# A change to a kernel

A Trainium2 kernel in Tile for eight cores. Each change is traced through the code before it is run; then its result is given, and at the end why.

## The inputs

From the reference program:

~~~python
D_MODEL = 1024
BATCH = 1
SEQ = 1024
DEPTH = 2
N_MIXERS = 2
N_LAYERS_A = (DEPTH + N_MIXERS - 1) // N_MIXERS
N_LAYERS_B = DEPTH // N_MIXERS
LRU_WIDTH = D_MODEL
LRU_HEADS = 4
LRU_HEAD_DIM = LRU_WIDTH // LRU_HEADS
CONV_WIDTH = 4
LRU_C = 8.0
MIN_RAD = 0.9
MAX_RAD = 0.999
POOL_WINDOWS = (2, 4, 8, 16)
POOL_GROUPS = len(POOL_WINDOWS)
POOL_GROUP_DIM = D_MODEL // POOL_GROUPS
D_FF = 4 * D_MODEL
N_MOD = 6
EPS = 1e-6
kernel_name = "hybrid_rglru_multiscale_pool_adaln"
_drawn_inputs = setup_float32
def setup_float32(seed: int = 0) -> dict:
    key = jax.random.key(0)
    ks = jax.random.split(key, 26)
    f32 = jnp.float32
    nrm = lambda k, shape, s: (jax.random.normal(k, shape, f32) * s)
    d, w, hd, na, nb = D_MODEL, LRU_WIDTH, LRU_HEAD_DIM, N_LAYERS_A, N_LAYERS_B
    rad = jnp.sqrt(jax.random.uniform(ks[15], (na, w), f32, MIN_RAD ** 2, MAX_RAD ** 2))
    return {
        "x": nrm(ks[0], (BATCH, SEQ, d), 1.0),
        "c": nrm(ks[1], (BATCH, d), 1.0),
        "w_mod": nrm(ks[2], (DEPTH, d, N_MOD * d), 0.5 * d ** -0.5),
        "b_mod": nrm(ks[3], (DEPTH, N_MOD * d), 0.02),
        "norm_mix_g": 1.0 + nrm(ks[4], (DEPTH, d), 0.05),
        "norm_ffn_g": 1.0 + nrm(ks[5], (DEPTH, d), 0.05),
        "lru_w_y": nrm(ks[6], (na, d, w), d ** -0.5),
        "lru_b_y": nrm(ks[7], (na, w), 0.02),
        "lru_w_in": nrm(ks[8], (na, d, w), d ** -0.5),
        "lru_b_in": nrm(ks[9], (na, w), 0.02),
        "lru_conv_w": nrm(ks[10], (na, CONV_WIDTH, w), CONV_WIDTH ** -0.5),
        "lru_conv_b": nrm(ks[11], (na, w), 0.02),
        "lru_w_a": nrm(ks[12], (na, LRU_HEADS, hd, hd), hd ** -0.5),
        "lru_b_a": nrm(ks[13], (na, LRU_HEADS, hd), 0.02),
        "lru_w_x": nrm(ks[14], (na, LRU_HEADS, hd, hd), hd ** -0.5),
        "lru_b_x": nrm(ks[16], (na, LRU_HEADS, hd), 0.02),
        "lru_lambda": jnp.log(rad) - jnp.log1p(-rad),
        "lru_w_out": nrm(ks[17], (na, w, d), w ** -0.5),
        "lru_b_out": nrm(ks[18], (na, d), 0.02),
        "pool_w": nrm(ks[19], (nb, POOL_GROUPS, POOL_GROUP_DIM, POOL_GROUP_DIM), POOL_GROUP_DIM ** -0.5),
        "pool_scale": 1.0 + nrm(ks[20], (nb, d), 0.1),
        "ffn_w1": nrm(ks[21], (DEPTH, d, D_FF), d ** -0.5),
        "ffn_w2": nrm(ks[22], (DEPTH, D_FF, d), D_FF ** -0.5),
        "final_norm_g": 1.0 + nrm(ks[23], (d,), 0.05),
    }
def setup_float32(seed=0):
    import zlib
    import numpy as np
    out = dict(_drawn_inputs(seed))
    spreads = {}
    factors = {'norm_mix_g': 3.223,
     'lru_b_y': 8.0,
     'lru_b_in': 5.359,
     'lru_conv_b': 5.288,
     'lru_b_a': 8.0,
     'lru_b_x': 8.0,
     'lru_b_out': 8.0,
     'norm_ffn_g': 3.31,
     'pool_scale': 3.232}
    for name, (base, spread) in spreads.items():
        noise = np.random.default_rng([zlib.crc32(name.encode()), seed]).standard_normal(out[name].shape)
        drawn = base * np.exp(spread * noise) if base else spread * noise
        out[name] = __import__('jax').numpy.asarray(drawn.astype(out[name].dtype))
    for name, factor in factors.items():
        out[name] = (out[name] * factor).astype(out[name].dtype)
    return out
def setup_inputs():
    return {k: jnp.asarray(v).astype(jnp.bfloat16) for k, v in setup_float32(0).items()}
~~~

## The kernel

This version passes the check below. Parts that the changes do not touch are left out, as marked.

~~~python
import numpy as np
import ml_dtypes
from concourse import mybir
import concourse.bass as bass
from concourse.libnrt import get_dma_mask_from_physical, logical_to_physical_core_id, PhysicalAddress
F32 = mybir.dt.float32
BF = mybir.dt.bfloat16
ALU = mybir.AluOpType
ACT = mybir.ActivationFunctionType
EPS = 1e-6
WINS = (2, 4, 8, 16)
def input_shard_spec():
# ... lines 13 to 22 left out
def _tables():
# ... lines 24 to 31 left out
    for r in range(8):
# ... lines 33 to 39 left out
        for g, w in enumerate(WINS):
# ... lines 41 to 43 left out
            else:
                first[r, :, g, :16] = band[:, g, :16]
                tt = np.arange(16)[:, None] - 16
                first[r, :16, g, 16:] = ((tt > th - w)) / float(w)
    return cst, band.astype(ml_dtypes.bfloat16), first.astype(ml_dtypes.bfloat16)
def kernel(tc, ins, outs):
    nc = tc.nc
    out = outs[0]
    POOL = mybir.EngineType.Pool
# ... lines 53 to 57 left out
    pid = nc.sync.partition_id()
    gpid = nc.gpsimd.partition_id()
    from contextlib import ExitStack
    es = ExitStack()
    with es:
        cp = es.enter_context(tc.sbuf_pool(name="cp", bufs=1))
        wp = es.enter_context(tc.sbuf_pool(name="wp", bufs=3))
# ... lines 65 to 68 left out
        V, S, G, PE = nc.vector, nc.scalar, nc.gpsimd, nc.tensor
        def mm(name="mm"):
            return pp.tile([128, 512], F32, name=name, tag="mm")
        def sm(name="sm"):
            return ps.tile([128, 512], F32, name=name, tag="sm")
        def T(shape, dt, name, tag=None):
            return cp.tile(shape, dt, name=name, tag=tag or name)
        SYNC = mybir.DependencyInfo(mybir.DependencyClass.Sync, mybir.DependencyReason.DATA)
        issued = []
        pace = [4]
        def load(dst, src):
            i = nc.sync.dma_start(out=dst, in_=src)
            if len(issued) >= pace[0]:
                tc.add_manual_dep(i.ins, issued[-pace[0]], SYNC, reason="load pacing")
            issued.append(i.ins.name)
            return i
        def load_split(dst, src, n):
            k = dst.shape[1] // n
            for i in range(n):
                load(dst[:, i * k:(i + 1) * k], src[:, i * k:(i + 1) * k])
        rows1 = T([8, 256], F32, "rows1")
# ... lines 90 to 96 stand in the diff
                        pattern=[[-1, 128]], channel_multiplier=1)
        dum = T([128, 1], F32, "dum")
        V.memset(dum[:], 1.0)
        ones = T([128, 128], BF, "ones")
        V.memset(ones[:], 1.0)
        def table(func):
            S.activation(dum[:], dum[:], func)
        lamr = T([4, 128], BF, "lamr")
        S.dma_start(out=lamr[:], in_=ins["lru_lambda"].rearrange("l (t p) -> (l t) p", p=128))
        crow = T([8, 128], BF, "crow")
        nc.sync.dma_start(out=crow[:], in_=ins["c"][0, :].rearrange("(t p) -> t p", p=128))
        wm1 = T([128, 8, 256], BF, "wm1")
        wmv = ins["w_mod"].rearrange("l (k p) e -> l p k e", p=128)
        for i in range(2):
            load(wm1[:, 4 * i:4 * i + 4, :], wmv[0, :, 4 * i:4 * i + 4, bass.ds(pid * 256, 256)])
        gmr = T([16, 128], BF, "gmr")
        nc.sync.dma_start(out=gmr[:], in_=ins["norm_mix_g"].rearrange("l (t p) -> (l t) p", p=128))
        xtt = T([128, 2, 1024], BF, "xtt")
# ... lines 115 to 125 stand in the diff
        prmB = T([44, 128], BF, "prmB")
        def rows_load(tile, srcs):
            a = 0
            for n, src in srcs:
                G.dma_start(out=tile[a:a + n, :], in_=src)
                a += n
# ... lines 132 to 152 stand in the diff
            w1[l] = wp.tile([128, 8, 2048], BF, name=f"w1_{l}", tag="wff")
# ... lines 154 to 170 stand in the diff
        def warm(n):
            w_ = sm("warm")
# ... lines 173 to 179 stand in the diff
            rows_load(prmA, (
                (4, ins["lru_b_in"].rearrange("l (t p) -> (l t) p", p=128)),
                (16, ins["lru_conv_w"].rearrange("l k (t p) -> (l k t) p", p=128)),
                (4, ins["lru_conv_b"].rearrange("l (t p) -> (l t) p", p=128)),
            ))
            epst = T([128, 1], F32, "epst")
            V.memset(epst[:], EPS)
            table(ACT.Tanh)
            cth = T([8, 128], F32, "cth")
            S.activation(cth[:], crow[:], ACT.Tanh, scale=0.5)
            la = T([4, 128], F32, "la")
            cs = T([8, 128], F32, "cs")
# ... lines 192 to 204 left out
            m1ps = sm("m1ps")
# ... lines 206 to 210 left out
            V.tensor_scalar(lw[:], le[:], 1.0, 1.0, ALU.add, ALU.subtract)
            lz = T([4, 128], F32, "lz")
            V.tensor_scalar(lz[:], lw[:], 0.0, None, ALU.is_equal)
            V.tensor_tensor(lw[:], lw[:], lz[:], ALU.add)
            V.reciprocal(lw[:], lw[:])
            V.tensor_tensor(lw[:], lw[:], le[:], ALU.mult)
            V.tensor_tensor(ll[:], ll[:], lz[:], ALU.add)
            ss = [T([128, 1], F32, f"ss{i}") for i in range(3)]
            rs = [T([128, 1], F32, f"rs{i}") for i in range(3)]
# ... lines 220 to 226 stand in the diff
                (4, ins["lru_b_a"].rearrange("l h (t p) -> (l h t) p", p=128)),
                (4, ins["lru_b_x"].rearrange("l h (t p) -> (l h t) p", p=128)),
                (4, ins["lru_b_y"].rearrange("l (t p) -> (l t) p", p=128)),
                (16, ins["norm_ffn_g"].rearrange("l (t p) -> (l t) p", p=128)),
                (8, ins["lru_b_out"].rearrange("l (t p) -> (l t) p", p=128)),
                (8, ins["pool_scale"].rearrange("l (t p) -> (l t) p", p=128)),
            ))
            htx = mm("htx")
# ... lines 235 to 248 left out
            xTb = T([128, 8, 256], BF, "xTb")
# ... lines 250 to 294 left out
            hT = T([128, 8, 260], BF, "hT")
# ... lines 296 to 324 left out
            ygp = []
            def wy_mm(f):
                p_ = mm("yg")
# ... lines 328 to 332 left out
            PB = T([128, 44], F32, "PB")
# ... lines 334 to 341 left out
            def conv(f):
                p_ = sm("cv")
# ... lines 344 to 352 left out
            av = thr
            tl = T([128, 4, 256], F32, "tl")
            uu = thi
            snd = T([128, 8], F32, "snd")
            def gate(f):
                hh, jt = f // 2, f % 2
                p_ = mm("gate")
                for g, w in enumerate((wa, wx)):
                    for it in range(2):
                        PE.matmul(p_[:, g * 256:g * 256 + 256], lhsT=w[:, 2 * hh + it, jt * 128:(jt + 1) * 128],
# ... lines 363 to 368 stand in the diff
                hs_ = slice(2 * hh, 2 * hh + 2)
                S.activation(tl[:, hs_, :], thr[:, hs_, :], ACT.Tanh, scale=-0.5)
                S.activation(av[:, hs_, :], thr[:, hs_, :], ACT.Exp)
            def head_u(hh):
                hs_ = slice(2 * hh, 2 * hh + 2)
                V.scalar_tensor_tensor(out=uu[:, hs_, :], in0=av[:, hs_, :], scalar=1.0, in1=uu[:, hs_, :], op0=ALU.add, op1=ALU.mult)
            for f in range(3):
# ... lines 376 to 390 stand in the diff
                mp = sm("mp")
                for q in range(n):
                    for k in range(8):
                        PE.matmul(mp[:, q:q + 1], lhsT=wmm[:, k, (q0 + q) * 128:(q0 + q + 1) * 128], rhs=condT[:, k:k + 1], start=k == 0, stop=k == 7)
                return mp
            def mod_rows(q0, n, bias, rows, sem, mp):
# ... lines 397 to 402 stand in the diff
                PE.transpose(mt[0:n, 0:128], ms[:], idf[:])
                mr = T([n, 128], F32, f"mr{q0}")
                V.tensor_tensor(mr[:], mt[0:n, 0:128], bias[:], ALU.add)
                inc = cc.remote_dma_broadcast_einops(rows[:], mr[:], remote_sem=sem, repeat="R q p -> S (R q) p")
                cc.wait_inc(sem, inc, acquire=[rows[:]])
            for hh in range(2):
                S.activation(tl[:, 2 * hh:2 * hh + 2, :], tl[:, 2 * hh:2 * hh + 2, :], ACT.Sqrt)
            mod_rows(0, 4, bm2, rows2, sems[2], mod_mm(0, 4))
            warm(46)
            head_u(1)
            G.tensor_tensor(uu[:, 1, :], uu[:, 1, :], tl[:, 1, :], ALU.mult)
            G.tensor_tensor(uu[:, 3, :], uu[:, 3, :], tl[:, 3, :], ALU.mult)
            V.tensor_tensor(uu[:, 0, :], uu[:, 0, :], tl[:, 0, :], ALU.mult)
            G.tensor_tensor(uu[:, 2, :], uu[:, 2, :], tl[:, 2, :], ALU.mult)
            for f in (0, 1, 3, 2):
                V.tensor_tensor_scan(tl[:, f, :], av[:, f, :], uu[:, f, :], 0.0, ALU.mult, ALU.add)
            V.tensor_copy(snd[:, 4:8].unsqueeze(2), tl[:, :, 255:256])
# ... lines 420 to 431 stand in the diff
            zh = T([16, 1024], BF, "zh")
            ev = T([128, 8, 1024], BF, "ev", tag="ev")
            mp2 = sm("mp2")
            PE.transpose(mp2[:, 0:32], rows2[:], idf[0:32, 0:32])
            warm(20)
            mt2 = T([128, 32], F32, "mt2")
            V.tensor_copy(mt2[:], mp2[:, 0:32])
            gtm0, shf0, scf0, gtf0 = (mt2[:, 8 * i:8 * i + 8] for i in range(4))
            Af = [T([128, 8], F32, f"Af{l}") for l in range(2)]
            shb = [T([128, 8], BF, f"shb{l}") for l in range(2)]
            def ffn_mod(l, sc, sh):
                V.scalar_tensor_tensor(out=Af[l][:], in0=sc, scalar=1.0, in1=PB[:, 12 + 8 * l:20 + 8 * l], op0=ALU.add, op1=ALU.mult)
                V.tensor_copy(shb[l][:], sh)
# ... lines 445 to 456 stand in the diff
            def cb(a, b):
                return cst[:, a:b].unsqueeze(1).broadcast_to([128, 4, 8])
            V.tensor_tensor(Am[:], pbv[:, 0:4, :], cb(0, 8), ALU.mult)
            V.tensor_tensor(Am[:], Am[:], cb(8, 16), ALU.add)
            V.tensor_tensor(Em[:], pbv[:, 4:8, :], cb(16, 24), ALU.mult)
            hin = T([128, 4, 8], F32, "hin")
            V.tensor_tensor_scan(hin[:].rearrange("p q r -> p (q r)"), Am[:].rearrange("p q r -> p (q r)"),
# ... lines 464 to 472 stand in the diff
                pa = PhysicalAddress.from_phys(peer)
                mask = get_dma_mask_from_physical(int(arm), peer)
                parts = [(dst, src, mask)]
                if int(arm) == 127:
                    low = mask & -mask
                    while bin(low).count("1") < 8:
                        low |= (mask & ~low) & -(mask & ~low)
                    h_ = dst.shape[0] // 2
                    parts = [(dst[0:h_], src[0:h_], low), (dst[h_:2 * h_], src[h_:2 * h_], mask & ~low)]
                for d_, s_, m_ in parts:
                    cc.remote_dma(d_, s_, remote_sem=sem, pid=pa.pnc, routing_id=pa.rid, dma_engine_mask=m_)
            def pair_send(dst, src, sem):
                for arm in tc.SwitchCoreId([POOL], n=128):
                    sibling(arm, dst, src, sem)
# ... lines 487 to 493 stand in the diff
                    PE.matmul(wps[d // 2][:, (d % 2) * 256:(d % 2) * 256 + 256], lhsT=wout[:, f, d * 128:(d + 1) * 128],
                              rhs=yv[:, f, :], start=(f == 0 and d % 2 == 0), stop=f == 3, skip_group_check=True)
            x1 = T([128, 8, 256], F32, "x1")
# ... lines 497 to 510 stand in the diff
            warm(14)
# ... lines 512 to 526 stand in the diff
                grp = [mm("up") for _ in range(NG)]
                stp = sm("stp")
                def stat(k):
                    PE.matmul(stp[:, 0:256], lhsT=ones[:], rhs=sqb[:, k, :], start=k == 0, stop=k == 7)
                pend = []
                def second():
# ... lines 533 to 539 left out
                def evac(f, p_):
                    S.copy(cv[l][:, f:f + 1], p_[:, 256:257])
                    t_ = rot.tile([128, 256], BF, name="t_", tag="t_", bufs=3)
                    V.scalar_tensor_tensor(out=t_[:], in0=s_[:], scalar=cv[l][:, f:f + 1], in1=p_[:, 0:256], op0=ALU.mult, op1=ALU.add)
                    second()
                    pend.append((f, t_))
                for k in range(8):
                    for f in range(NG):
                        PE.matmul(grp[f][:, 0:257], lhsT=w1[l][:, k, f * 128:(f + 1) * 128], rhs=xA[:, k, 0:257], start=k == 0, stop=k == 7)
                    if k >= 3 and k < 7:
# ... lines 550 to 555 stand in the diff
                    evac(f, grp[f])
                for f in range(NG, 16):
                    p_ = mm("up2")
                    for k in range(8):
                        PE.matmul(p_[:, 0:257], lhsT=w1[l][:, k, f * 128:(f + 1) * 128], rhs=xA[:, k, 0:257], start=k == 0, stop=k == 7)
                    evac(f, p_)
# ... lines 562 to 564 left out
                return mse
        gbc = T([128, 1024], BF, "gbc", tag="xh")
        bandG = T([128, 4, 256], BF, "bandG", tag="xn1")
        bandA = T([128, 4, 256], BF, "bandA", tag="xn2")
        bfx = T([128, 4, 32], BF, "bfx")
        wpl = T([128, 8, 256], BF, "wpl")
        load(gbc[:], ins["final_norm_g"][:].partition_broadcast(128))
# ... lines 572 to 587 stand in the diff
            mt3 = T([128, 48], F32, "mt3")
            shm1, scm1, gtm1, shf1, scf1, gtf1 = (mt3[:, 8 * i:8 * i + 8] for i in range(6))
            A1 = T([128, 8], F32, "A1")
            gs1 = T([128, 8], F32, "gs1")
            wpA = wpl
            g_hi = T([48, 128], BF, "g_hi", tag="prmB")
            g_lo = T([48, 128], BF, "g_lo", tag="prmA")
            def layer1_mod(f):
                if f == 6:
                    mod_rows(4, 6, bm3, rows3, cc.sems[18], mp1)
                if f != 13:
                    return
                mp3 = sm("mp3")
                PE.transpose(mp3[:, 0:48], rows3[:], idf[0:48, 0:48])
                V.tensor_copy(mt3[:], mp3[:, 0:48])
                ffn_mod(1, scf1, shf1)
                V.tensor_copy(g_hi[:], rows3[:])
                V.tensor_tensor(g_lo[:], rows3[:], g_hi[:], ALU.subtract)
                V.scalar_tensor_tensor(out=A1[:], in0=scm1, scalar=1.0, in1=gm[:, 8:16], op0=ALU.add, op1=ALU.mult)
                V.tensor_tensor(gs1[:], gtm1, PB[:, 36:44], ALU.mult)
# ... lines 608 to 614 stand in the diff
            xb2 = T([128, 8, 256], BF, "xb2", tag="dg")
            x2 = x1
            def arrive(ds):
                for d in ds:
                    V.tensor_tensor(xb2[:, d, :], x1[:, d, :], qr_f[:, d, :], ALU.add)
                    S.activation(sqb[:, d, :], xb2[:, d, :], ACT.Square)
            def arrive2(ds):
                for d in ds:
                    V.tensor_tensor(x2[:, d, :], x1[:, d, :], qr_f[:, d, :], ALU.add)
            pieces = ((0, 1), (2, 3), (4, 5), (6,), (7,))
            for i, ds in enumerate(pieces):
                p_ = mm("dn")
                for a, d in enumerate(ds):
                    for f in range(16):
                        PE.matmul(p_[:, a * 256:a * 256 + 256], lhsT=w2[0][:, f, d * 128:(d + 1) * 128],
                                  rhs=us[:, f, :], start=f == 0, stop=f == 15)
                sl = slice(ds[0], ds[-1] + 1)
                for a, d in enumerate(ds):
                    V.scalar_tensor_tensor(out=qf[:, d, :], in0=p_[:, a * 256:a * 256 + 256], scalar=gtf0[:, d:d + 1], in1=r2[:], op0=ALU.mult, op1=ALU.mult)
                pair_send(qr_f[:, sl, :], qf[:, sl, :], sf[i])
                for d in ds:
                    (V if i > 2 else G).tensor_tensor(x1[:, d, :], x1[:, d, :], qf[:, d, :], ALU.add)
                if i < 2:
# ... lines 638 to 645 stand in the diff
            zps = [[mm("z") for _ in range(2)] for _ in range(2)]
            def zmm(g):
                for tt in range(2):
                    for i in range(2):
                        PE.matmul(zps[tt][g // 2][:, (g % 2) * 256:(g % 2) * 256 + 256], lhsT=xb2[:, 2 * g + i, tt * 128:(tt + 1) * 128],
# ... lines 651 to 653 left out
            def sstm(ds):
# ... lines 655 to 663 left out
            gtb = T([128, 1024], F32, "gtb", tag="tl")
            for half in range(2):
                gp = mm("gp")
                for t in range(4):
                    R = 40 + 4 * half + t
                    for i, part in enumerate((g_hi, g_lo)):
                        PE.matmul(gp[:, t * 128:(t + 1) * 128], lhsT=idb[0:48, R:R + 1].broadcast_to([48, 128]), rhs=part[:], start=i == 0, stop=i == 1)
                gps.append(gp)
            rst = T([128, 2], F32, "rst")
            V.tensor_scalar(rst[:], sst[:, 0:2], 1.0 / 1024, EPS, ALU.mult, ALU.add)
# ... lines 674 to 684 stand in the diff
            for arm in tc.SwitchCoreId([POOL], n=128):
                r = arm.logical % 8
                tgt = logical_to_physical_core_id(arm.logical - r + (r + 2) % 8, arm.node_id_4)
                pa = PhysicalAddress.from_phys(tgt)
                cc.remote_dma(zh[:], zs[1][112:128, :], remote_sem=sz, pid=pa.pnc, routing_id=pa.rid,
                              dma_engine_mask=get_dma_mask_from_physical(int(arm), tgt))
                src = logical_to_physical_core_id(arm.logical - r + (r + 6) % 8, arm.node_id_4)
# ... lines 692 to 726 stand in the diff
            def token_major(f):
# ... lines 728 to 737 stand in the diff
                    tt = f - 9
                    tp = sm("tp")
                    tpb = tp[:].bitcast(BF)
                    for d in range(8):
                        PE.transpose(tpb[:, d * 128:(d + 1) * 128], x3b[:, d, tt * 128:(tt + 1) * 128], idb[:])
                    S.copy(xtm[:, tt, :], tpb[:])
            ffn_up(1, token_major)
            q1 = T([128, 2, 1024], BF, "q1", tag="hT")
            x4 = [T([128, 1024], F32, "x4a", tag="xTb"), T([128, 1024], F32, "x4b", tag="dg")]
            fo = T([128, 2, 1024], BF, "fo", tag="xtt")
# ... lines 748 to 774 stand in the diff
                S.activation(fo[:, tt, 0:512], x4[tt][:, 0:512], ACT.Copy, scale=fr[:, tt:tt + 1])
                V.scalar_tensor_tensor(out=fo[:, tt, 512:1024], in0=x4[tt][:, 512:1024], scalar=fr[:, tt:tt + 1], in1=gbc[:, 512:1024], op0=ALU.mult, op1=ALU.mult)
                for arm in tc.SwitchCoreId([POOL], n=128):
                    r = arm.logical % 8
                    phys = [logical_to_physical_core_id(arm.logical - r + q, arm.node_id_4) for q in range(8)]
                    pa = PhysicalAddress.from_phys(phys[0])
                    j, h = r // 2, r % 2
                    pr = slice(64 * h, 64 * h + 64)
                    if r:
                        cc.remote_dma(ev[pr, 2 * j + tt, :], fo[pr, tt, :], remote_sem=sg[4 * tt + j], pid=pa.pnc, routing_id=pa.rid,
                                      dma_engine_mask=get_dma_mask_from_physical(int(arm), phys[0]))
                    else:
# ... lines 787 to 793 stand in the diff
~~~

## The check

Each version is built for the chip and then run in the instruction-level simulator with its race detector on. The run must end, and the outputs must be finite and agree with the reference within bounds. A version can fail by a data race, a semaphore race, a deadlock, NaN or inf, wrong values, a read of memory that it has not written, or a refusal by the build. The simulator fills memory that was never written with NaN and refuses most reads of bytes that still belong to an earlier tile. Tile gives a tile its slot at its first write; tiles of one tag take their slots in the order in which the code first writes them, while other ready work may be reordered; a deadlock over slots is found when the kernel is built.

## Change 1, to the kernel above

~~~diff
--- before.py
+++ after.py
@@ -90,7 +90,7 @@
         rows2 = T([32, 128], F32, "rows2")
         rows3 = T([48, 128], F32, "rows3")
         pfx = T([64, 128], F32, "pfx")
-        qr_m = T([128, 8, 256], BF, "qr_m")
+        qr_m = [T([128, 4, 256], BF, f"qr_m{i}") for i in range(2)]
         idf = T([128, 128], F32, "idf")
         G.memset(idf[:], 0.0)
         G.affine_select(out=idf[:], in_=idf[:], compare_op=ALU.not_equal, fill=1.0, base=0,
@@ -115,11 +115,11 @@
         xt = [xtt[:, i] for i in range(2)]
         xh = T([4, 1024], BF, "xh")
         gbase = (gpid // 2) * 256
+        bm1 = T([1, 256], BF, "bm1")
+        G.dma_start(out=bm1[:], in_=ins["b_mod"][0:1, bass.ds(gpid * 256, 256)])
         for i in range(2):
             G.dma_start(out=xt[i], in_=ins["x"][0, bass.ds(gbase + i * 128, 128), :])
         G.dma_start(out=xh[:], in_=ins["x"][0, bass.ds((gbase + 1020) % 1024, 4), :])
-        bm1 = T([1, 256], BF, "bm1")
-        nc.sync.dma_start(out=bm1[:], in_=ins["b_mod"][0:1, bass.ds(pid * 256, 256)])
         cst = T([128, 32], F32, "cst")
         nc.sync.dma_start(out=cst[:], in_=cst_d[bass.ds(pid, 1), :, :].rearrange("r p c -> (r p) c"))
         prmA = T([24, 128], BF, "prmA")
@@ -132,21 +132,8 @@
         wyin = T([128, 2, 8, 512], BF, "wyin", tag="ev")
         win = wyin[:, 0]
         wy = wyin[:, 1]
-        load_split(win, ins["lru_w_in"][0].rearrange("(k p) f -> p k f", p=128), 4)
-        wax = T([128, 2, 4, 256], BF, "wax")
-        wa, wx = wax[:, 0], wax[:, 1]
-        load(wa, ins["lru_w_a"][0].rearrange("h (i p) j -> p (h i) j", p=128))
-        load(wx, ins["lru_w_x"][0].rearrange("h (i p) j -> p (h i) j", p=128))
-        load_split(wy, ins["lru_w_y"][0].rearrange("(k p) f -> p k f", p=128), 4)
-        wmm = wp.tile([128, 8, 1280], BF, name="wmm", tag="wff")
-        for i in range(4):
-            load(wmm[:, 2 * i:2 * i + 2, 0:512], wmv[0, :, 2 * i:2 * i + 2, bass.ds(pid * 512 + 2048, 512)])
-        bm2 = T([4, 128], BF, "bm2")
-        bm3 = T([6, 128], BF, "bm3")
-        nc.sync.dma_start(out=bm2[:], in_=ins["b_mod"][0, bass.ds(pid * 512 + 2048, 512)].rearrange("(q p) -> q p", p=128))
-        nc.sync.dma_start(out=bm3[:], in_=ins["b_mod"][1, bass.ds(pid * 768, 768)].rearrange("(q p) -> q p", p=128))
-        wout = T([128, 4, 1024], BF, "wout")
-        load_split(wout, ins["lru_w_out"][0].rearrange("(k p) f -> p k f", p=128), 4)
+        winv = ins["lru_w_in"][0].rearrange("(k p) f -> p k f", p=128)
+        load(win[:, 0:2], winv[:, 0:2])
         w1 = [None, None]
         w2 = [None, None]
         def load_w1(l):
@@ -154,17 +141,13 @@
             v = ins["ffn_w1"][l].rearrange("(k p) f -> p k f", p=128)
             for hf in range(2):
                 for i in range(8):
-                    if l == 1 and hf == 0 and i == 1:
-                        pace[0] = 4
                     load(w1[l][:, i, hf * 1024:(hf + 1) * 1024], v[:, i, hf * 1024:(hf + 1) * 1024])
-        def load_w2(l):
-            w2[l] = wp.tile([128, 16, 1024], BF, name=f"w2_{l}", tag="wff")
-            load_split(w2[l], ins["ffn_w2"][l].rearrange("(k p) f -> p k f", p=128), 16)
-        pace[0] = 3
-        load_w1(0)
-        for i in range(8):
-            load(wmm[:, i, 512:1280], wmv[1, :, i, bass.ds(pid * 768, 768)])
-        load_w2(0)
+        def load_w2(l, lo, hi):
+            if lo == 0:
+                w2[l] = wp.tile([128, 16, 1024], BF, name=f"w2_{l}", tag="wff")
+            v = ins["ffn_w2"][l].rearrange("(k p) f -> p k f", p=128)
+            for i in range(lo, hi):
+                load(w2[l][:, i:i + 1], v[:, i:i + 1])
         idb = T([128, 128], BF, "idb")
         V.tensor_copy(idb[:], idf[:])
         wps0 = [None]
@@ -173,7 +156,7 @@
             for i in range(n):
                 PE.matmul(w_[:, 0:128], lhsT=ones[:], rhs=ones[:], start=True, stop=True)
         with tc.collective(replica_groups=[list(range(8))],
-                           shared_outs=[rows1[:], rows2[:], pfx[:], qr_m[:]],
+                           shared_outs=[rows1[:], rows2[:], pfx[:], qr_m[0][:], qr_m[1][:]],
                            sems=5) as cc0:
             cc = cc0
             sems = list(cc.sems)
@@ -220,7 +203,33 @@
             junk0 = T([128, 1024], BF, "junk0", tag="gl")
             junk1 = T([128, 1024], BF, "junk1", tag="xc")
             mrow = T([1, 256], F32, "mrow")
-            V.tensor_tensor(mrow[:], m1ps[0:1, 0:256], bm1[:], ALU.add)
+            mri = V.tensor_tensor(mrow[:], m1ps[0:1, 0:256], bm1[:], ALU.add)
+            issued.append(mri.ins.name)
+            pace[0] = 1
+            load(win[:, 2:4], winv[:, 2:4])
+            issued.append(mri.ins.name)
+            load(win[:, 4:6], winv[:, 4:6])
+            pace[0] = 4
+            load(win[:, 6:8], winv[:, 6:8])
+            wax = T([128, 2, 4, 256], BF, "wax")
+            wa, wx = wax[:, 0], wax[:, 1]
+            load(wa, ins["lru_w_a"][0].rearrange("h (i p) j -> p (h i) j", p=128))
+            load(wx, ins["lru_w_x"][0].rearrange("h (i p) j -> p (h i) j", p=128))
+            load_split(wy, ins["lru_w_y"][0].rearrange("(k p) f -> p k f", p=128), 4)
+            wmm = wp.tile([128, 8, 1280], BF, name="wmm", tag="wff")
+            for i in range(4):
+                load(wmm[:, 2 * i:2 * i + 2, 0:512], wmv[0, :, 2 * i:2 * i + 2, bass.ds(pid * 512 + 2048, 512)])
+            bm2 = T([4, 128], BF, "bm2")
+            bm3 = T([6, 128], BF, "bm3")
+            nc.sync.dma_start(out=bm2[:], in_=ins["b_mod"][0, bass.ds(pid * 512 + 2048, 512)].rearrange("(q p) -> q p", p=128))
+            nc.sync.dma_start(out=bm3[:], in_=ins["b_mod"][1, bass.ds(pid * 768, 768)].rearrange("(q p) -> q p", p=128))
+            wout = T([128, 4, 1024], BF, "wout")
+            load_split(wout, ins["lru_w_out"][0].rearrange("(k p) f -> p k f", p=128), 4)
+            pace[0] = 3
+            load_w1(0)
+            for i in range(8):
+                load(wmm[:, i, 512:1280], wmv[1, :, i, bass.ds(pid * 768, 768)])
+            load_w2(0, 0, 4)
             inc = cc.remote_dma_broadcast_einops(rows1[:], mrow[:], remote_sem=sems[0], repeat="R p f -> S (R p) f")
             cc.wait_inc(sems[0], inc, acquire=[rows1[:]])
             rows_load(prmB, (
@@ -363,6 +372,7 @@
                                   rhs=xc[:, 2 * hh + it, :], start=it == 0, stop=it == 1)
                 S.activation(thr[:, f, :], p_[:, 0:256], ACT.Tanh, bias=bah[:, f:f + 1], scale=0.5, accum_out=thsum[:, f:f + 1])
                 S.activation(thi[:, f, :], p_[:, 256:512], ACT.Tanh, bias=bah[:, 4 + f:5 + f], scale=0.5)
+            def gate_v(f):
                 V.tensor_scalar(thr[:, f, :], thr[:, f, :], 1.0, k2[:, f:f + 1], ALU.add, ALU.mult)
                 V.scalar_tensor_tensor(out=uu[:, f, :], in0=thi[:, f, :], scalar=1.0, in1=xc[:, f, :], op0=ALU.add, op1=ALU.mult)
             def head(hh):
@@ -376,15 +386,26 @@
                 conv(f)
             gate(0)
             conv(3)
+            gate_v(0)
             gate(1)
+            gate_v(1)
             gate(2)
+            gate_v(2)
             head(0)
             gate(3)
+            gate_v(3)
             head(1)
             ts_ = T([128, 4], F32, "ts_")
             V.scalar_tensor_tensor(out=ts_[:], in0=thsum[:], scalar=256.0, in1=k2[:], op0=ALU.add, op1=ALU.mult)
             S.activation(snd[:, 0:4], ts_[:], ACT.Exp)
             head_u(0)
+            zcol = T([128, 1], F32, "zcol")
+            G.memset(zcol[:], 0.0)
+            P_ = T([128, 4, 256], BF, "P_", tag="xn1")
+            def prods(f):
+                V.tensor_tensor_scan(P_[:, f, :], av[:, f, :], zcol[:].broadcast_to([128, 256]), 1.0, ALU.mult, ALU.add)
+            prods(0)
+            prods(1)
             for f in range(4):
                 wy_mm(f)
             def mod_mm(q0, n):
@@ -397,6 +418,7 @@
                 if q0 == 0:
                     ms = T([128, n], F32, f"ms{q0}")
                     V.tensor_copy(ms[:], mp[:, 0:n])
+                    prods(2)
                 else:
                     ms = mp
                 mt = sm("mt")
@@ -420,12 +442,16 @@
             pt = sm("pt")
             PE.transpose(pt[0:8, 0:128], snd[:], idf[:])
             prow = T([8, 128], F32, "prow")
+            gl = T([128, 4, 256], BF, "gl", tag="gl")
+            for f in range(4):
+                S.activation(gl[:, f, :], ygp[f][:, 0:256], ACT.Gelu_apprx_tanh, bias=PB[:, 8 + f:9 + f])
+            V.tensor_tensor(tl[:, 0, :], tl[:, 0, :], gl[:, 0, :], ALU.mult)
             V.tensor_copy(prow[:], pt[0:8, 0:128])
             inc = cc.remote_dma_broadcast_einops(pfx[:], prow[:], remote_sem=sems[1], repeat="R q p -> S (R q) p")
             cc.wait_inc(sems[1], inc, acquire=[pfx[:]])
-            gl = T([128, 4, 256], BF, "gl", tag="gl")
+            prods(3)
             for f in range(4):
-                S.activation(gl[:, f, :], ygp[f][:, 0:256], ACT.Gelu_apprx_tanh, bias=PB[:, 8 + f:9 + f])
+                G.tensor_tensor(P_[:, f, :], P_[:, f, :], gl[:, f, :], ALU.mult)
             table(ACT.Sqrt)
             qr_f = T([128, 8, 256], BF, "qr_f", tag="xtt")
             qr_l = T([128, 2, 1024], BF, "qr_l", tag="wm1")
@@ -445,12 +471,16 @@
             ffn_mod(0, scf0, shf0)
             gbo = T([128, 8], F32, "gbo")
             V.scalar_tensor_tensor(out=gbo[:], in0=gtm0, scalar=0.5, in1=PB[:, 28:36], op0=ALU.mult, op1=ALU.mult)
+            gth = T([128, 8], F32, "gth")
+            V.tensor_scalar(gth[:], gtm0, 0.5, None, ALU.mult)
+            for f in range(1, 4):
+                V.tensor_tensor(tl[:, f, :], tl[:, f, :], gl[:, f, :], ALU.mult)
             for i in range(4):
                 G.memset(ev[:, 2 * i:2 * i + 2, :].bitcast(F32), 0.0)
             G.memset(qr_l[:].bitcast(F32), 0.0)
             pb = sm("pb")
             PE.transpose(pb[:, 0:64], pfx[:], idf[0:64, 0:64])
-            warm(40)
+            warm(16)
             pbv = pb[:, 0:64].rearrange("p (r q) -> p q r", q=8)
             Am = T([128, 4, 8], F32, "Am")
             Em = T([128, 4, 8], F32, "Em")
@@ -464,9 +494,8 @@
                                  Em[:].rearrange("p q r -> p (q r)"), 0.0, ALU.mult, ALU.add)
             yv = T([128, 4, 256], BF, "yv", tag="xn0")
             def yvf(f):
-                V.scalar_tensor_tensor(out=yv[:, f, :], in0=tl[:, f, :], scalar=0.5, in1=gl[:, f, :], op0=ALU.mult, op1=ALU.mult)
+                V.scalar_tensor_tensor(out=yv[:, f, :], in0=P_[:, f, :], scalar=hin[:, f, 7:8], in1=tl[:, f, :], op0=ALU.mult, op1=ALU.add)
             for f in range(4):
-                V.tensor_tensor_scan(tl[:, f, :], av[:, f, :], uu[:, f, :], hin[:, f, 7:8], ALU.mult, ALU.add)
                 yvf(f)
             def sibling(arm, dst, src, sem):
                 peer = int(arm) ^ 1
@@ -487,7 +516,8 @@
                 cc.wait_inc(sem, 16, acquire=[dst])
             xA = T([128, 8, 258], BF, "xA", tag="thr")
             sqb = T([128, 8, 256], BF, "sqb", tag="thi")
-            qm = T([128, 8, 256], BF, "qm", tag="hT")
+            qmt = T([128, 8, 256], BF, "qm", tag="hT")
+            qm = qmt
             wps = [mm("wo") for _ in range(4)]
             for f in range(4):
                 for d in range(8):
@@ -497,14 +527,14 @@
             def qmd(d):
                 src = wps[d // 2][:, (d % 2) * 256:(d % 2) * 256 + 256]
                 if d % 4 < 2:
-                    S.activation(qm[:, d, :], src, ACT.Identity, scale=gtm0[:, d:d + 1], bias=gbo[:, d:d + 1])
+                    S.activation(qm[:, d, :], src, ACT.Identity, scale=gth[:, d:d + 1], bias=gbo[:, d:d + 1])
                 else:
-                    V.tensor_scalar(qm[:, d, :], src, gtm0[:, d:d + 1], gbo[:, d:d + 1], ALU.mult, ALU.add)
+                    V.tensor_scalar(qm[:, d, :], src, gth[:, d:d + 1], gbo[:, d:d + 1], ALU.mult, ALU.add)
             for half in range(2):
                 for d in range(4 * half, 4 * half + 4):
                     qmd(d)
                 sl = slice(4 * half, 4 * half + 4)
-                pair_send(qr_m[:, sl, :], qm[:, sl, :], sems[3 + half])
+                pair_send(qr_m[half][:], qm[:, sl, :], sems[3 + half])
             mp1p = mod_mm(4, 6)
             mp1 = T([128, 6], F32, "mp1")
             S.copy(mp1[:], mp1p[:, 0:6])
@@ -512,15 +542,16 @@
             V.tensor_copy(xA[:, :, 256:257], shb[0][:].unsqueeze(2))
             def norm_x(d, l):
                 S.activation(xA[:, d, 0:256], x1[:, d, :], ACT.Copy, scale=Af[l][:, d:d + 1])
-            def norm_sq(d):
+            def norm_sq(d, c=0):
                 if d < 3:
-                    G.tensor_tensor(sqb[:, d, :], x1[:, d, :], x1[:, d, :], ALU.mult)
+                    G.tensor_tensor(sqb[:, d, c:256], x1[:, d, c:256], x1[:, d, c:256], ALU.mult)
                 elif d < 5:
-                    V.tensor_tensor(sqb[:, d, :], x1[:, d, :], x1[:, d, :], ALU.mult)
+                    V.tensor_tensor(sqb[:, d, c:256], x1[:, d, c:256], x1[:, d, c:256], ALU.mult)
                 else:
-                    S.activation(sqb[:, d, :], x1[:, d, :], ACT.Square)
+                    S.activation(sqb[:, d, c:256], x1[:, d, c:256], ACT.Square)
             us = T([128, 16, 256], BF, "us", tag="wout")
             cv = [T([128, 16], F32, f"cv{l}") for l in range(2)]
+            mses = [None]
             def ffn_up(l, extra=None):
                 s_ = rot.tile([128, 256], F32, name="s_", tag="s_", bufs=1)
                 NG = 5
@@ -550,6 +581,7 @@
                         stat(2 * k - 6)
                         stat(2 * k - 5)
                 mse = rot.tile([128, 256], F32, name="mse", tag="mse", bufs=1)
+                mses[0] = mse
                 V.tensor_scalar(mse[:], stp[:, 0:256], 1.0 / 1024, EPS, ALU.mult, ALU.add)
                 S.activation(s_[:], mse[:], ACT.Sqrt)
                 for f in range(NG):
@@ -572,16 +604,22 @@
         load(bandG[:], band_d[:, :, :])
         load(bfx[:], first_d[bass.ds(pid, 1), :, :, :].rearrange("r p g c -> (r p) g c"))
         load(wpl[:], ins["pool_w"][0].rearrange("g (i p) j -> p (g i) j", p=128))
-        with tc.collective(replica_groups=[list(range(8))], shared_outs=[rows3[:], qr_f[:], qr_l[:], zh[:], ev[:]], sems=19) as cc1:
+        with tc.collective(replica_groups=[list(range(8))], shared_outs=[rows3[:], qr_f[:], qr_l[:], zh[:], ev[:]], sems=20) as cc1:
             cc = cc1
-            sf, sz, sl_, sg = list(cc.sems[0:5]), cc.sems[5], list(cc.sems[6:10]), list(cc.sems[10:18])
+            sf, sz, sl_, sg = list(cc.sems[0:5]), cc.sems[5], list(cc.sems[6:10]) + [cc.sems[19]], list(cc.sems[10:18])
+            G.tensor_tensor(x1[:, 6:8, :], xTb[:, 6:8, :], qm[:, 6:8, :], ALU.add)
+            V.tensor_tensor(x1[:, 0:4, :], xTb[:, 0:4, :], qm[:, 0:4, :], ALU.add)
             for d in range(8):
-                if d % 4 == 0:
-                    V.tensor_tensor(x1[:, d:d + 4, :], xTb[:, d:d + 4, :], qm[:, d:d + 4, :], ALU.add)
-                last = V.tensor_tensor(x1[:, d, :], x1[:, d, :], qr_m[:, d, :], ALU.add)
+                if d == 2:
+                    V.tensor_tensor(x1[:, 4:6, :], xTb[:, 4:6, :], qm[:, 4:6, :], ALU.add)
+                last = V.tensor_tensor(x1[:, d, :], x1[:, d, :], qr_m[d // 4][:, d % 4, :], ALU.add)
                 norm_x(d, 0)
-            issued.append(last.ins.name)
+                if d == 4:
+                    issued.append(last.ins.name)
             pace[0] = 1
+            load_w2(0, 4, 5)
+            pace[0] = 4
+            load_w2(0, 5, 16)
             load_w1(1)
             for d in range(8):
                 norm_sq(d)
@@ -608,7 +646,7 @@
                 G.tensor_copy(bandA[:], bandG[:])
                 G.tensor_copy(bandA[:, :, 0:16], bfx[:, :, 0:16])
             mse = ffn_up(0, layer1_mod)
-            load_w2(1)
+            load_w2(1, 0, 10)
             r2 = rot.tile([128, 256], F32, name="r2", tag="jk", bufs=1)
             V.reciprocal(r2[:], mse[:])
             qf = T([128, 8, 256], BF, "qf", tag="hT")
@@ -638,8 +676,10 @@
                     for d in range(4 * i, 4 * i + 4):
                         S.activation(wpA[:, d, :], wpl[:, d, :], ACT.Copy, scale=A1[:, d:d + 1])
                 if i:
+                    if i == 4:
+                        arrive2(pieces[2])
                     arrive(pieces[i - 1])
-                    if i < 4:
+                    if i < 3:
                         arrive2(pieces[i - 1])
             sst = sm("sst")
             gps = []
@@ -674,11 +714,9 @@
             S.activation(rst[:], rst[:], ACT.Sqrt)
             V.reciprocal(rst[:], rst[:])
             zs = [T([128, 1024], BF, f"zs{tt}", tag=("xr", "xc")[tt]) for tt in range(2)]
-            for g in range(4):
-                cs_ = slice(g * 256, g * 256 + 256)
-                po_ = slice((g % 2) * 256, (g % 2) * 256 + 256)
-                S.activation(zs[1][:, cs_], zps[1][g // 2][:, po_], ACT.Copy, scale=rst[:, 1:2])
-                V.tensor_scalar(zs[0][:, cs_], zps[0][g // 2][:, po_], rst[:, 0:1], None, ALU.mult)
+            for tt in (1, 0):
+                S.activation(zs[tt][:, 0:512], zps[tt][0][:], ACT.Copy, scale=rst[:, tt:tt + 1])
+                V.tensor_scalar(zs[tt][:, 512:1024], zps[tt][1][:], rst[:, tt:tt + 1], None, ALU.mult)
             for half in range(2):
                 S.copy(gtb[:, half * 512:(half + 1) * 512], gps[half][:])
             arrive2((6, 7))
@@ -692,35 +730,43 @@
                 cc.wait_inc(sz, bin(get_dma_mask_from_physical(src, int(arm))).count("1"), acquire=[zh[:]])
             x3 = x1
             pos = []
-            def halo(jp):
-                for a in range(2):
-                    jt = 2 * jp + a
-                    o = a * 256
-                    js = slice(jt * 128, (jt + 1) * 128)
-                    PE.matmul(pos[jp][:, o:o + 16], lhsT=zh[:, js], rhs=bfx[0:16, jp, 16:32], start=False, stop=True, skip_group_check=True)
             for jp in range(4):
                 p_ = mm("po")
                 pos.append(p_)
-                if jp > 1:
-                    halo(jp - 2)
-                for a in range(2):
-                    jt = 2 * jp + a
-                    o = a * 256
-                    js = slice(jt * 128, (jt + 1) * 128)
-                    PE.matmul(p_[:, o:o + 256], lhsT=zs[0][:, js], rhs=bandA[:, jp, :], start=a == 0, stop=True, skip_group_check=True)
-                    PE.matmul(p_[:, o + 128:o + 256], lhsT=zs[1][:, js], rhs=bandG[:, jp, 0:128], start=False, stop=True, skip_group_check=True)
+                for tt in (1, 0):
+                    for a in range(2):
+                        jt = 2 * jp + a
+                        js = slice(jt * 128, (jt + 1) * 128)
+                        if tt:
+                            PE.matmul(p_[:, a * 256 + 128:a * 256 + 256], lhsT=zs[1][:, js], rhs=bandG[:, jp, 0:128], start=a == 0, stop=False, skip_group_check=True)
+                        else:
+                            PE.matmul(p_[:, a * 256:a * 256 + 256], lhsT=zs[0][:, js], rhs=bandA[:, jp, :], start=False, stop=True, skip_group_check=True)
             V.tensor_copy(xA[:, :, 256:257], shb[1][:].unsqueeze(2))
-            for jp in range(4):
-                p_ = pos[jp]
-                if jp == 0:
-                    halo(2)
-                    halo(3)
-                for a in range(2):
-                    d = 2 * jp + a
-                    V.scalar_tensor_tensor(out=x3[:, d, :], in0=p_[:, a * 256:a * 256 + 256], scalar=gs1[:, d:d + 1], in1=x2[:, d, :], op0=ALU.mult, op1=ALU.add)
-                    norm_x(d, 1)
+            hp = sm("hp")
+            warm(10)
+            for jt in range(8):
+                js = slice(jt * 128, (jt + 1) * 128)
+                PE.matmul(hp[:, jt * 16:jt * 16 + 16], lhsT=zs[0][:, js], rhs=bandA[:, jt // 2, 0:16], start=True, stop=False, skip_group_check=True)
+                PE.matmul(hp[:, jt * 16:jt * 16 + 16], lhsT=zh[:, js], rhs=bfx[0:16, jt // 2, 16:32], start=False, stop=True, skip_group_check=True)
+            hq = T([128, 8, 16], F32, "hq")
+            def c8(v):
+                return v.unsqueeze(2).broadcast_to([128, 8, 16])
             for d in range(8):
-                norm_sq(d)
+                xi = V.scalar_tensor_tensor(out=x3[:, d, 16:256], in0=pos[d // 2][:, (d % 2) * 256 + 16:(d % 2) * 256 + 256], scalar=gs1[:, d:d + 1], in1=x2[:, d, 16:256], op0=ALU.mult, op1=ALU.add)
+                if d == 3:
+                    V.tensor_tensor(hq[:], hp[:, 0:128].rearrange("p (d c) -> p d c", c=16), c8(gs1[:]), ALU.mult)
+                    V.tensor_tensor(x3[:, :, 0:16], x2[:, :, 0:16], hq[:], ALU.add)
+                    V.tensor_tensor(xA[:, :, 0:16], x3[:, :, 0:16], c8(Af[1][:]), ALU.mult)
+                    G.tensor_tensor(sqb[:, :, 0:16], x3[:, :, 0:16], x3[:, :, 0:16], ALU.mult)
+                if d == 5:
+                    issued.append(xi.ins.name)
+                S.activation(xA[:, d, 16:256], x3[:, d, 16:256], ACT.Copy, scale=Af[1][:, d:d + 1])
+            for d in range(8):
+                norm_sq(d, 16)
+            pace[0] = 1
+            load_w2(1, 10, 11)
+            pace[0] = 4
+            load_w2(1, 11, 16)
             x3b = T([128, 8, 256], BF, "x3b", tag="hT")
             xtm = T([128, 2, 1024], BF, "xtm", tag="wax")
             rt1 = T([128, 2], F32, "rt1")
@@ -728,10 +774,8 @@
                 if f == 5:
                     st = sm("st")
                     for tt in range(2):
-                        for d in range(8):
-                            PE.matmul(st[:, tt:tt + 1], lhsT=sqb[:, d, tt * 128:(tt + 1) * 128], rhs=ones[:, 0:1], start=d == 0, stop=d == 7)
-                    V.tensor_scalar(rt1[:], st[:, 0:2], 1.0 / 1024, EPS, ALU.mult, ALU.add)
-                    V.reciprocal(rt1[:], rt1[:])
+                        PE.transpose(st[:, tt:tt + 1], mses[0][0:1, tt * 128:(tt + 1) * 128], idf[0:1, 0:1])
+                    V.reciprocal(rt1[:], st[:, 0:2])
                     for d in range(8):
                         S.activation(x3b[:, d, :], x3[:, d, :], ACT.Copy)
                 if f in (9, 10):
@@ -748,27 +792,33 @@
             fs = T([128, 2, 4], F32, "fs")
             fr = T([128, 2], F32, "fr")
             ov = out[0].rearrange("(r p) d -> p r d", p=128)
-            for tt in range(2):
-                V.memset(fs[:, tt, :], 0.0)
-                for half in range(2):
-                    hsl = slice(half * 512, (half + 1) * 512)
-                    p_ = mm("dn1")
-                    for f in range(16):
-                        PE.matmul(p_[:], lhsT=us[:, f, tt * 128:(tt + 1) * 128], rhs=w2[1][:, f, hsl], start=f == 0, stop=f == 15)
-                    V.scalar_tensor_tensor(out=q1[:, tt, hsl], in0=p_[:], scalar=rt1[:, tt:tt + 1], in1=gtb[:, hsl], op0=ALU.mult, op1=ALU.mult)
-                    sem = sl_[2 * tt + half]
-                    for arm in tc.SwitchCoreId([POOL], n=128):
-                        pr = slice(64, 128) if arm.logical % 2 == 0 else slice(0, 64)
-                        sibling(arm, qr_l[pr, tt, hsl], q1[pr, tt, hsl], sem)
-                    cc.wait_inc(sem, 16, acquire=[qr_l[:, tt, hsl]])
-                    V.tensor_tensor(x4[tt][:, hsl], xtm[:, tt, hsl], q1[:, tt, hsl], ALU.add)
-                    for e in range(2):
-                        esl = slice(half * 512 + e * 256, half * 512 + e * 256 + 256)
-                        V.tensor_tensor(x4[tt][:, esl], x4[tt][:, esl], qr_l[:, tt, esl], ALU.add)
-                        jk = T([128, 256], BF, "jkk", tag="cs")
-                        S.activation(jk[:], x4[tt][:, esl], ACT.Square, accum_out=fs[:, tt, 2 * half + e:2 * half + e + 1])
-                    if half == 0:
-                        V.tensor_tensor(x4[tt][:, hsl], x4[tt][:, hsl], gbc[:, hsl], ALU.mult)
+            V.memset(fs[:], 0.0)
+            parts = ((0, 0, 512), (0, 512, 512), (1, 0, 512), (1, 512, 256), (1, 768, 256))
+            def down(i):
+                tt, c0, n = parts[i]
+                sl = slice(c0, c0 + n)
+                p_ = mm("dn1")
+                for f in range(16):
+                    PE.matmul(p_[:, 0:n], lhsT=us[:, f, tt * 128:(tt + 1) * 128], rhs=w2[1][:, f, sl], start=f == 0, stop=f == 15)
+                V.scalar_tensor_tensor(out=q1[:, tt, sl], in0=p_[:, 0:n], scalar=rt1[:, tt:tt + 1], in1=gtb[:, sl], op0=ALU.mult, op1=ALU.mult)
+                for arm in tc.SwitchCoreId([POOL], n=128):
+                    pr = slice(64, 128) if arm.logical % 2 == 0 else slice(0, 64)
+                    sibling(arm, qr_l[pr, tt, sl], q1[pr, tt, sl], sl_[i])
+                cc.wait_inc(sl_[i], 16, acquire=[qr_l[:, tt, sl]])
+            def own(i):
+                tt, c0, n = parts[i]
+                sl = slice(c0, c0 + n)
+                V.tensor_tensor(x4[tt][:, sl], xtm[:, tt, sl], q1[:, tt, sl], ALU.add)
+            def recv(i):
+                tt, c0, n = parts[i]
+                for e in range(c0, c0 + n, 256):
+                    esl = slice(e, e + 256)
+                    V.tensor_tensor(x4[tt][:, esl], x4[tt][:, esl], qr_l[:, tt, esl], ALU.add)
+                    jk = T([128, 256], BF, "jkk", tag="cs")
+                    S.activation(jk[:], x4[tt][:, esl], ACT.Square, accum_out=fs[:, tt, e // 256:e // 256 + 1])
+            def premul(tt):
+                G.tensor_tensor(x4[tt][:, 0:512], x4[tt][:, 0:512], gbc[:, 0:512], ALU.mult)
+            def final(tt):
                 V.reduce_sum(fr[:, tt:tt + 1], fs[:, tt, :], axis=mybir.AxisListType.X)
                 S.activation(fr[:, tt:tt + 1], fr[:, tt:tt + 1], ACT.Sqrt, scale=1.0 / 1024, bias=epst[:])
                 V.reciprocal(fr[:, tt:tt + 1], fr[:, tt:tt + 1])
@@ -787,7 +837,27 @@
                         for q in range(4):
                             n = sum(bin(get_dma_mask_from_physical(phys[2 * q + e], int(arm))).count("1") for e in range(2) if 2 * q + e)
                             cc.wait_inc(sg[4 * tt + q], n, acquire=[ev[:, 2 * q + tt, :]])
-                nc.sync.dma_start(out=ov[0:64, tt, :], in_=fo[0:64, tt, :])
-                nc.sync.dma_start(out=ov[64:128, tt, :], in_=ev[64:128, tt, :])
-                for q in range(1, 4):
-                    nc.sync.dma_start(out=ov[:, 2 * q + tt, :], in_=ev[:, 2 * q + tt, :])
+                with tc.If(pid == 0):
+                    nc.sync.dma_start(out=ov[0:64, tt, :], in_=fo[0:64, tt, :])
+                    nc.sync.dma_start(out=ov[64:128, tt, :], in_=ev[64:128, tt, :])
+                    for q in range(1, 4):
+                        nc.sync.dma_start(out=ov[:, 2 * q + tt, :], in_=ev[:, 2 * q + tt, :])
+            down(0)
+            own(0)
+            down(1)
+            recv(0)
+            premul(0)
+            own(1)
+            down(2)
+            recv(1)
+            final(0)
+            own(2)
+            down(3)
+            own(3)
+            down(4)
+            recv(2)
+            premul(1)
+            own(4)
+            recv(3)
+            recv(4)
+            final(1)
~~~

### Trace

1. Hunks in order.
- `qr_m` becomes two [128,4,256] tiles. `bm1` moves to the Pool DMA queue.
- `win`, `wax`, `wy`, `wmm`, `bm2`, `bm3`, `wout`, `w1` and part of `w2` load later, paced on `mri`. `load_w2` gets bounds.
- The gate's vector half becomes `gate_v`. `P_` (tag `xn1`) holds running products. `gl` is computed earlier.
- The second scan is replaced by `P_*hin + tl`. `gth` carries the 0.5.
- `x1` is summed in pieces. `norm_sq` gets a column start. `mses` exposes `mse`. cc1 has 20 semaphores.
- `arrive2` for piece 2 is delayed. The `zs` evacuation is regrouped. The halo moves to a new PSUM tile `hp`, with `hq`.
- `rt1` comes from a transpose of `mse`.
- The down projection becomes five parts. The output DMAs sit under `tc.If(pid == 0)`.

2. Pacing at the start. `issued.append(mri.ins.name)` with `pace[0] = 1` makes `load(win[:, 2:4]...)` depend on `issued[-1]`, which is mri. mri is appended again, so `win[:, 4:6]` also depends on it. With pace 4 the list ends mri, L2:4, mri, L4:6, so `win[:, 6:8]` depends on the first mri. Could mri need a DMA queued behind these? It reads `m1ps`, which depends on `wm1` and `crow`, both issued on SP earlier, and `bm1`, now on Pool with `gpid`. No cycle is printed. Lines 192 to 210 are left out; all weights moved are for stages after mri in the printed code.

3. Names after the move. `wax`, `wa`, `wx`, `wmm`, `bm2`, `bm3` and `wout` are assigned before `gate`, `mod_mm`, `mod_rows` and the `wps` loop run. `w1`, `w2` and `load_w1` are defined before the collective. No name is read unset.

4. Slots of `wff`, three of them. First writes are `wmm`, `w1_0`, `w2_0` (by `load_w2(0, 0, 4)`), `w1_1`, `w2_1`. `w1_1` takes `wmm`'s slot, whose last reader is `mod_mm(4, 6)`, before cc1. `w2_1` takes `w1_0`'s, free after `ffn_up(0)`. `load_w2(0, 4, 16)` covers indices 4 to 15 and precedes the layer 0 down matmuls. For layer 1, 0 to 9 and then 10 to 15 are loaded. All sixteen are written before being read.

5. Could the SP queue stall in a circle? `load_w2(0, 4, 5)` depends on the `x1` add of d=4, which needs `qr_m[1]` from the sibling and nothing queued later on SP. `load_w2(1, 10, 11)` depends on `xi` of d=5, which needs `pos[2]`, so `zs`, `bandA` and `bandG`; the bands were loaded before cc1. `bandG` waits for the release of `P_`, whose last reader is `yvf`. Every edge points backward.

6. Running products. `tensor_tensor_scan(P_[:, f, :], av, zcol broadcast, 1.0, mult, add)` gives P_t = a_t·P_(t-1) + 0, and `G.memset(zcol[:], 0.0)` writes zcol first. The f values 0, 1, 2, 3 come from the two direct calls, `mod_rows` with q0 = 0, and the call before the Pool multiply; each appears once. The output is bf16 while the state starts from an immediate; the Trainium skill does not say that a bf16 scan output is refused, and VectorE computes in fp32.

7. Algebra of the recurrence. With zero initial state tl is the local part, so h = tl + P·hin. `tl` is multiplied by gl (f=0 early, 1 to 3 later) and `P_` by gl on Pool, so yv = gl·h. Does the early multiply damage the prefix message? `V.tensor_copy(snd[:, 4:8]...)` reads tl column 255 before it in program order, so the dependency holds. The missing 0.5 is in `gth`, used in both branches of `qmd`, and `gbo` keeps its own. The values agree.

8. `gl` uses tag `gl` after `junk0`; its inputs `ygp` and `PB` are written earlier. Pool operands `P_` and `gl` are both SBUF, so the rule that GpSimd cannot touch PSUM is kept.

9. Sum into x1. Columns 6:8 on Pool, 0:4 on Vector, 4:6 at d=2, each before its `qr_m[d // 4][:, d % 4, :]` add. d=5 reads `qr_m[1][:,1]`, filled from `qm[:, 4:8]`. Indices agree.

10. `arrive2`: i=1 and i=2 handle pieces 0 and 1; i=4 handles piece 2 after `arrive(pieces[2])` at i=3; `arrive2((6, 7))` handles the rest. Each d is added once, and `arrive` reads x1 before the in-place update.

11. Pool mixing in `pos`. For a tile, tt=1, a=0 writes columns 128:256 with start and clears the bank's bits. a=1 writes 384:512 with bits clear. Then tt=0 writes 0:256: 0:128 overwrites, 128:256 adds. a=1 likewise. The Trainium skill's PSUM page gives this overwrite-or-add rule. Columns 0:16 lack the halo but are never read.

12. `hp`. For each jt, the first matmul with start clears bits bank-wide and the second adds `zh` on the same 16 columns. jt=1's start clears jt=0's bits after jt=0 is complete, and data stays. Could jt=1's start overtake jt=0's `zh` matmul, which waits for a remote transfer? Both write one bank of one tile on one engine, and such TensorE pairs get queue order; the PE also runs matmuls in order. The pair stays intact. The last, jt=7, is the same, ending at column 128.

13. The `sm` tag: `warm(10)` writes first, then `hp`; `hp` is freed by the `hq` multiply, and `stp` follows. No tile needs a later one to release it.

14. Split norm. `hq` is written before `x3[:, :, 0:16]`, which needs every x2, complete after `arrive2((6, 7))`. Columns 16:256 come from the loop, and xA and sqb have the same split; `norm_sq(d, 16)` fills the rest. `hq`'s one PSUM input is legal on VectorE.

15. `rt1`. `mses[0]` is set before the evacuation loop of `ffn_up(1)`, so the read at f=5 gets layer 1's mse. Row 0 holds per-token mean plus EPS, since `ones` sums into all partitions. The transpose is [1,128] to [128,1] with `idf[0:1, 0:1]`. Two transposes in one bank clear bits, not data. The reciprocal equals the former one.

16. Down parts. Semaphores `sl_` are 6 to 9 and 19; `sems[18]` serves `mod_rows` and 10 to 17 serve `sg`, so none is shared. Each `sl_[i]` is waited on once for 16; for arm 127 the two masks split the engines and, with 64 partitions, each half gets its share.

17. Order on Pool: sends for parts 0, 1, 2, then `final(0)`, then 3, 4, then `final(1)`. Core 0's wait in `final(0)` needs the others' parts 0 and 1, whose sends precede it everywhere. `premul(0)` follows `recv(0)`, so the squares read the unscaled values; `premul(1)` follows `recv(2)`. fs indices 0 to 3 are each written per tt. No cycle and no missing part.

18. `tc.If(pid == 0)` holds only SP DMAs, and pid was read on SP. Previously every core wrote its own out, yet non-zero cores had only their own `fo` and zeros, so only core 0's result could match the reference. Whether the comparison object is accepted is not shown; a comparison such as `rv < n` is the usual form.

19. Weighing: no fault was found. The riskiest new access is the accumulation of `zh` into `hp` after another start in the bank; it is closed by the queue order of the paired `start=True` / `start=False` lines. Residual doubt lies with the bf16 scan, the If and left-out space. The forecast is that the check should pass.

Verdict before the run: it passes the check (chance of passing: 80 in 100).

### Result

The version passed the check.

## Why change 1 passed

A near version read memory that it had not written, or went out of bounds:

~~~text
concourse.bass_interp.WorkerFailure: Worker process crashed during simulation: 1 (exit code 1), 2 (exit code 1), 3 (exit code 1), 4 (exit code 1), 5 (exit code 1), 6 (exit code 1), 7 (exit code 1), 8 (exit code 1)
Worker 1 raised RuntimeError: Attempt to read data for sbuf tensor P__567 (id: 77) accessed memory that's potentially conflicting with
- xn1_352 (line 75, id: 57)
(The other workers' errors are in this exception's `raised`, and on stderr.)
~~~

From that version to this one:

~~~diff
--- before.py
+++ after.py
@@ -450,4 +450,5 @@
             inc = cc.remote_dma_broadcast_einops(pfx[:], prow[:], remote_sem=sems[1], repeat="R q p -> S (R q) p")
             cc.wait_inc(sems[1], inc, acquire=[pfx[:]])
+            prods(3)
             for f in range(4):
                 G.tensor_tensor(P_[:, f, :], P_[:, f, :], gl[:, f, :], ALU.mult)
@@ -473,5 +474,4 @@
             gth = T([128, 8], F32, "gth")
             V.tensor_scalar(gth[:], gtm0, 0.5, None, ALU.mult)
-            prods(3)
             for f in range(1, 4):
                 V.tensor_tensor(tl[:, f, :], tl[:, f, :], gl[:, f, :], ALU.mult)
~~~

The easiest place to break is the fourth slice of `P_`. `prods(0)` and `prods(1)` stand before the `wy_mm` loop, and `prods(2)` runs in `mod_rows` for `q0 == 0`. `prods(3)` stands directly before `G.tensor_tensor(P_[:, f, :], P_[:, f, :], gl[:, f, :], ALU.mult)`, whose f=3 trip reads `P_[:, 3, :]`. That call writes the slice first, so Tile records a read after a write and orders Pool behind Vector. `yvf(3)` then reads the scaled product.

In the near version the call came after the `gth` lines, hence after the Pool loop. Tile orders accesses by the order in which the code traces them, so f=3 read the slice before its scan. `P_` has tag `xn1`, and those bytes had belonged to an earlier tile. The message says so: a read of `P_` "potentially conflicting with" `xn1_352`. It gives no slice or instruction, but moving `prods(3)` is the only difference between the versions.

The deciding rule is that every slice is written, in traced order, before its first read. The code shows the order, and the message shows the refusal. On a chip the near version would likely use stale bytes and then overwrite the multiplied slice with an unscaled product (not run).

The trace in hindsight. No step that bears on the result proved false, but two details are wrong. Step 5 says that the bands were loaded before cc1; that holds for `bandG` only, since `bandA` is filled on Pool by `G.tensor_copy(bandA[:], bandG[:])` in `layer1_mod`, inside cc1, still ahead of its use. Step 1 lists `win`, `bm2` and `bm3` among the loads paced on `mri`; `win[:, 0:2]` is loaded before `mri` is traced, and `bm2` and `bm3` are plain `nc.sync.dma_start` calls with no manual dependency. Step 6 decided it: it counted f = 0, 1, 2, 3 over all four calls and placed the last "before the Pool multiply", which is the exact difference from the near version. Step 19 instead ranked `hp` as the riskiest access; steps 11 and 12 close that by the accumulate rule and by TensorE's program order.

The pass settles, for build and simulator, the open doubts about the bf16 scan output, `tc.If(pid == 0)` and space.

Step 2 rests partly on left-out code between `cs` and `mrow`; step 13 on the depth of the `sm` pool, which is not printed.

To carry over. When a per-slice producer is unrolled into calls scattered among other work, list each slice's write and first read in code order; the loop that reads all slices must reach each slice only after the call that writes it.
